# A change to a kernel

A Trainium2 kernel in raw Bass. Each change is traced through the code before it is run; then its result is given, and at the end why.

## The inputs

From the reference program:

~~~python
D_MODEL = 1024
BATCH = 1
SEQ = 1024
DEPTH = 1
DEC_BATCH = 8
DEC_SEQ = 1
PAST_LEN = 8192
PAGE_SIZE = 128
MIX_WIDTH = D_MODEL
LRU_WIDTH = (3 * MIX_WIDTH) // 8
LRU_HEADS = 6
LRU_HEAD_DIM = LRU_WIDTH // LRU_HEADS
CONV_WIDTH = 4
LRU_C = 8.0
MLSTM_WIDTH = (3 * MIX_WIDTH) // 8
MLSTM_HEADS = 4
MLSTM_HEAD_DIM = MLSTM_WIDTH // MLSTM_HEADS
MLSTM_CHUNK = 128
POOL_WIDTH = MIX_WIDTH - LRU_WIDTH - MLSTM_WIDTH
POOL_WINDOWS = (2, 4, 8, 16)
POOL_GROUPS = 4
POOL_GROUP_DIM = POOL_WIDTH // POOL_GROUPS
POOL_BUF = 15
D_FF = 4 * D_MODEL
EPS = 1e-6
IN_COLS = 2 * LRU_WIDTH + 4 * MLSTM_WIDTH + 2 * MLSTM_HEADS + POOL_WIDTH
kernel_name = "hybrid_rglru_mlstm_pool_decode_step"
~~~

The reference program's inputs, by name, type and shape:

~~~text
x_prompt: float32 [1, 1024, 1024]
x_sample: float32 [8, 1, 1024]
state_lru_h: float32 [1, 8, 384]
state_lru_conv: float32 [1, 8, 3, 384]
state_mlstm_C: float32 [1, 8, 4, 96, 96]
state_mlstm_n: float32 [1, 8, 4, 96]
state_mlstm_m: float32 [1, 8, 4]
state_pool: float32 [1, 8, 15, 256]
c_prompt: float32 [1, 1024]
c_sample: float32 [8, 1024]
norm1_g: float32 [1, 1024]
norm2_g: float32 [1, 1024]
w_ada: float32 [1, 1024, 6144]
b_ada: float32 [1, 6144]
w_in: float32 [1, 1024, 2568]
conv_w: float32 [1, 4, 384]
conv_b: float32 [1, 384]
lru_wa: float32 [1, 6, 64, 64]
lru_ba: float32 [1, 6, 64]
lru_wx: float32 [1, 6, 64, 64]
lru_bx: float32 [1, 6, 64]
lru_lam: float32 [1, 384]
mlstm_bi: float32 [1, 4]
mlstm_bf: float32 [1, 4]
mlstm_norm_g: float32 [1, 4, 96]
pool_w: float32 [1, 4, 64, 64]
pool_scale: float32 [1, 4, 64]
w_out: float32 [1, 1024, 1024]
w_ff1: float32 [1, 1024, 4096]
w_ff2: float32 [1, 4096, 1024]
final_g: float32 [1024]
~~~

## The kernel

This version passes the check below. Parts that the changes do not touch are left out, as marked.

~~~python
from contextlib import ExitStack
import numpy as np
import concourse.bass as bass
from concourse import mybir
ALU = mybir.AluOpType
ACT = mybir.ActivationFunctionType
AX_X = mybir.AxisListType.X
F32 = mybir.dt.float32
F32R = mybir.dt.float32r
P = 128
D = 1024
SEQ = 1024
DEC = 8
TOK = SEQ + DEC
CH = TOK // 3
NCH = 3
LAST = CH - DEC
KT = D // P
LRU_T = 3
ML_T = 3
POOL_T = 2
HEADS, HD = 4, 96
HV = HD + 1
# ... lines 24 to 28 left out
LC = 128
NLC = SEQ // LC
# ... lines 31 to 33 left out
NADA = 6 * KT
AH = KT // 2
NPAIR = NADA // 2
ADA_START = (0, 4, 1, 5, 2, 6, 3, 7)
ADA_FIRST = 2 * len(ADA_START)
N_MIX = 2 * LRU_T + 3 * ML_T + POOL_T
N_KQO = LRU_T + 3 * ML_T
N_OUT = KT
N_FF = FF_BLOCKS * 2 * KT
OUT_USES = 2 * KT
N_UNITS = N_MIX + OUT_USES + N_FF
RAW = 4
FUS = 4
# ... lines 47 to 53 left out
N_EARLY_W = 3
R0 = NADA - N_EARLY_W
# ... lines 56 to 63 left out
UNIT_KIND = [("k", 0), ("k", 1)] + [("xr", t) for t in range(3)] + [("k", 2)] + [("q", t) for t in range(3)] + \
# ... lines 65 to 67 left out
def unit_of(kind, t):
    return UNIT_KIND.index((kind, t))
def plan_mix():
    raws = [("ADA", i, h) for i in ADA_START for h in range(2)]
# ... lines 72 to 95 left out
    for kt in range(KT):
# ... lines 97 to 100 left out
    for kt in range(KT):
        p.append(("N", 2, kt))
        if kt in (4, 7):
# ... lines 104 to 107 left out
    after = {6: [("G1",)], 7: [("G2",)], 9: [("G3",)], 10: [("LRUC", 0)], 11: [("G4",)],
             12: [("LRUG", 0)], 13: [("LRUA", 0)], 14: [("LRUM", 0)], 15: [("LRUC", 1)],
             17: [("LRUG", 1)], 18: [("LRUA", 1)], 19: [("LRUM", 1)], 20: [("LRUC", 2)],
             22: [("LRUG", 2)], 23: [("LRUA", 2)], 24: [("LRUM", 2)], 25: [("SMA",)],
             26: [("TS",), ("LD", 0)]}
    o = 3 * N_KQO - 3 * ML_T
    for i, at in enumerate((1, 3, 5, 8, 10, 13, 16, 19)):
# ... lines 115 to 117 left out
    for at, steps in ((0, [("SMK",)]), (2, [("SMB", 0)]), (3, [("SMB", 1)]), (7, [("SMB", 2)]), (8, [("SMB", 3)]),
                      (9, [("LDO", 0)]), (10, [("SMC",), ("Y", 0)]), (12, [("Y", 1), ("POOLV", 0)]),
                      (14, [("YS",)]), (15, [("Y", 2), ("POOLV", 1)]), (16, [("Y", 3)]), (17, [("POOL", 0), ("POOLD",)]), (18, [("POOL", 1), ("Y", 4)]),
                      (19, [("Y", 5)]), (21, [("Y", 6)]), (22, [("Y", 7)])):
        after.setdefault(o + at, []).extend(steps)
    for u in range(2, N_MIX):
        for c in range(NCH):
# ... lines 125 to 127 left out
            elif u - 2 < len(pairs):
                p.append(refill(("ADA", pairs[u - 2], c - 1)))
            if c == 1 and u + 1 < N_MIX:
                p.append(refill(("W", u + 1)))
# ... lines 132 to 138 stand in the diff
def bank_uses(plan):
    count = {b: 0 for b in AUX}
    use = {}
    def add(key, bank):
        use[key] = (bank, count[bank])
        count[bank] += 1
    for s in plan:
# ... lines 146 to 154 left out
        elif k in ("G1", "G2", "G3", "G4", "Y", "YS"):
# ... lines 156 to 166 left out
        elif k == "AB":
            add(("A", s[1]), "X1")
            add(("B", s[1]), "X2")
# ... lines 170 to 183 stand in the diff
        self.sem, self.base, self.off = sem, 0, 0
    @property
    def at(self):
        return self.base + self.off
    def enter(self, i, per):
        self.before, self.per = self.at, per
# ... lines 190 to 195 left out
def plan_pieces(plan):
    out = []
    for s in plan:
        if s[0] == "N":
# ... lines 200 to 211 stand in the diff
    use = bank_uses(plan)
    pieces = plan_pieces(plan)
    full_at = {k: n for n, (k, _) in enumerate(pieces)}
    target = dict(pieces)
    P_MIX = len(pieces)
# ... lines 217 to 225 left out
    U_FF = N_MIX + OUT_USES
    SKEW = OUT_USES - N_OUT
# ... lines 228 to 233 left out
    with ExitStack() as ctx:
        SLOT = TOK * 4
# ... lines 236 to 240 left out
        def at(name, shape, off, dt=F32):
            return nc.alloc_sbuf_tensor_at(name, shape, dt, offset=off)
# ... lines 243 to 245 left out
        H_hi = new("H_hi", [P, KT, TOK], F32R)
        H_lo = new("H_lo", [P, KT, TOK], F32R)
# ... lines 248 to 250 left out
        RAWW = new("RAWW", [P, RAW, KT * P])
        W_hi = new("W_hi", [P, 2, KT * P], F32R)
        W_lo = new("W_lo", [P, 2, KT * P], F32R)
        rX = region(KT * SLOT)
        X = at("X", [P, KT, TOK], rX)
        slot = [rY + k * SLOT for k in range(2 * KT)]
        X0T = at("X0T", [P, KT, TOK], rY)
        WV_hi = at("WV_hi", [P, KT, VCOLS], slot[8], F32R)
        XR = [at(f"XR{t}", [P, SEQ + CONV - 1], slot[3 + t]) for t in range(3)]
# ... lines 260 to 265 stand in the diff
        INVS = at("INVS", [P, CH], rH + (5 + POOL_FIN) * SLOT)
        WR = [at(f"WR{u}", [P, KT * P], slot[12 + u]) for u in range(N_EARLY_W)]
        HS = [at(f"HS{t}", [P, TOK], slot[8 + t]) for t in range(3)]
        PA = [at(f"PA{j}", [P, TOK], slot[1 + j]) for j in range(2)]
        PB = [at(f"PB{j}", [P, TOK], slot[6 + j]) for j in range(2)]
# ... lines 271 to 283 left out
        NM, EX = inx("NM", [P, HEADS, LC]), inx("EX", [P, HEADS, LC])
        KW, CN = inx("KW", [P, HEADS, HD]), inx("CN", [HD, HEADS, HV])
        T1, NUM = inx("T1", [P, HEADS, HV]), inx("NUM", [P, HEADS, HV])
        HM = [inx(f"HM{b}", [P, HEADS, HD]) for b in range(4)]
        OT = inx("OT", [P, ML_T, LC])
        FU = new("FU", [P, FUS, 3 * LC])
        ST = [new(f"ST{b}", [P, TOK]) for b in range(2)]
        rN = region(14 * LC * 4)
        SQ, SS = at("SQ", [P, 2, CH], rN), at("SS", [P, TOK], rN + 2 * CH * 4)
        GT = at("GT", [P, 2, CH], rN)
# ... lines 294 to 302 left out
        SG = inx("SG", [P, 3 * ML_T, DEC])
        BDL = at("BDL", [P, 2 * LRU_T, P], slot[0])
        BDP = new("BDP", [P, POOL_T, P])
# ... lines 306 to 325 left out
        DB = [ctx.enter_context(nc.psum_tensor(f"D{c}", [P, 512], F32)) for c in range(NCH)]
        XB = {n: ctx.enter_context(nc.psum_tensor(n, [P, 512], F32)) for n in AUX}
# ... lines 328 to 333 left out
        def col(name, k=0, n=1, p0=0, p1=P):
            a = _COLS[name][0] + k
            return COLS[p0:p1, a:a + n]
# ... lines 337 to 348 left out
        def sem(name):
            return ctx.enter_context(nc.semaphore(name))
        d_full = [sem(f"dense{c}_full") for c in range(NCH)]
        d_free = [sem(f"dense{c}_free") for c in range(NCH)]
        x_full = {b: sem(f"{b}_full") for b in AUX}
        x_free = {b: sem(f"{b}_free") for b in AUX}
        raw_in = [sem(f"raw{r}_in") for r in range(RAW)]
        w_hi_ready, w_lo_ready = sem("w_hi_ready"), sem("w_lo_ready")
        full_ready = sem("full_ready")
        hi_ready, lo_ready = sem("hi_ready"), sem("lo_ready")
        sq_ready, ss_done = sem("sq_ready"), sem("ss_done")
# ... lines 360 to 384 left out
        ld_kqv = [sem(f"ld_kqv{b}") for b in range(2)]
# ... lines 386 to 395 left out
        fin_ready, out_done = sem("fin_ready"), sem("out_done")
# ... lines 397 to 428 left out
        def bank(key):
            return XB[use[key][0]]
        def wait_full(e, key):
            b, n = use[key]
            e.wait_ge(x_full[b], n + 1)
        def free(key):
            return x_free[use[key][0]]
        block = ctx.enter_context(nc.Block())
        @block.sync
        def _(sp):
# ... lines 439 to 461 left out
            for s in plan:
# ... lines 463 to 481 left out
                elif k == "D" and s[2] == NCH - 1:
                    u = s[1]
                    kind, t = UNIT_KIND[u]
# ... lines 485 to 546 left out
                    sp.dma_start(HS8[:], sy_d).then_inc(ld_y8, 16)
                elif k == "LDO":
# ... lines 549 to 556 stand in the diff
            wait_full(sp, ("A", NLC - 1))
            wait_full(sp, ("U", NLC - 1))
# ... lines 559 to 562 left out
            sp.dma_start(O["C_p"], CN[:]).then_inc(c_out, 16)
            sp.wait_ge(full_ready, full_at[("Y", NLC - 1)] + 1)
# ... lines 565 to 567 left out
            sp.dma_start(O["m_p"], MP[:]).then_inc(out_done, 16)
# ... lines 569 to 592 left out
            for kt in range(POOL_FIN, KT):
                sp.wait_ge(fin_ready, (NCH - 1) * KT + kt - POOL_FIN + 1)
                store(kt, NCH - 1)
                if kt in POOL_STORED:
                    sp.wait_ge(fin_pool, POOL_STORED.index(kt) + 1)
                    store(POOL_STORED.index(kt), NCH - 1)
            sp.wait_ge(s_out, 32)
            sp.wait_ge(out_done, 16 * (7 + NCH * KT))
        def piece_views(where, f):
            kind, kt, t0, n = where
            hi, lo = (Y_hi, Y_lo) if kind in ("Y", "Y3") else (H_hi, H_lo)
            if kind in ("Y3", "HS"):
                w = ML_T if kind == "Y3" else KT
                return hi[:, kt:kt + w, t0:t0 + n], lo[:, kt:kt + w, t0:t0 + n], \
                    FU[:, f, 0:w * n].rearrange("p (j t) -> p j t", j=w)
            return hi[:, kt, t0:t0 + n], lo[:, kt, t0:t0 + n], FU[:, f, 0:n]
# ... lines 609 to 617 stand in the diff
        def u_unit(j):
            return N_MIX - LRU_T - POOL_T + j
        def pool_windows(e, j, link):
            U, A, B = ST[u_unit(j) % 2], PA[j], PB[j]
# ... lines 622 to 634 left out
        def steps_of(paired=None):
# ... lines 636 to 642 left out
        def next_parts(paired):
            out = {}
# ... lines 645 to 651 stand in the diff
        FF_SLOT = [(P_FF + q) % FUS for q in range(PER)]
        @block.gpsimd
        def _(pool):
            def w_lo(u, raw, s, src=None):
                pool.wait_ge(w_hi_ready, u + 1)
                hi_v, lo_v = (WZ_hi[:], WZ_lo[:]) if s is None else (W_hi[:, s, :], W_lo[:, s, :])
                nc.gpsimd.tensor_tensor(lo_v, RAWW[:, raw, :] if src is None else src[:], hi_v.bitcast(F32),
                                        ALU.subtract).then_inc(w_lo_ready, 1)
            def lo(n, hi_v, lo_v, fu_v):
                pool.wait_ge(hi_ready, n + 1)
                nc.gpsimd.tensor_tensor(lo_v, fu_v, hi_v.bitcast(F32), ALU.subtract).then_inc(lo_ready, 1)
# ... lines 663 to 667 left out
            def add_square(n, c, s, square=None):
                pool.wait_ge(sq_ready, (n if square is None else square) + (N_SQ + 1))
                nc.gpsimd.tensor_tensor(SS[:, c * CH:(c + 1) * CH], SS[:, c * CH:(c + 1) * CH], SQ[:, s, :],
                                        ALU.add).then_inc(ss_done, 1)
                pool.wait_ge(ss_done, n + 1)
            nc.gpsimd.memset(SS[:], 0.0).then_inc(ss_zero, 1)
            for s in plan:
# ... lines 675 to 680 left out
                elif k == "N":
                    lo(full_at[s], *views(s))
# ... lines 683 to 695 stand in the diff
                        pool.wait_ge(d_free[c], u_unit(0) + 1)
                    pool_windows(nc.gpsimd, 0, link)
                    pool.wait_ge(u_kept, 1)
                    U = ST[u_unit(0) % 2]
                    for e, ((p0, p1), src) in enumerate(zip(HALVES, (PA[0], PB[0]))):
                        link(nc.gpsimd.tensor_scalar(src[p0:p1, 0:SEQ], src[p0:p1, 0:SEQ], col("inv_win", 0, 1, p0, p1), None, ALU.mult))
                        nc.gpsimd.tensor_tensor(U[p0:p1, 0:SEQ], src[p0:p1, 0:SEQ], U[p0:p1, 0:SEQ], ALU.subtract).then_inc(u_diff, 1)
# ... lines 703 to 705 left out
            def units(first, g, hidden=None, piece=None, square=None, paired=None):
                parts = next_parts(paired)
                for q, (j, c, _, _) in enumerate(steps_of(paired)):
                    if q in parts:
                        v = parts[q][0]
                        w_lo(g * RAW + (first + v), (first + v + R0) % RAW, (first + v) % 2)
                    if hidden is not None:
                        f = hidden * RAW + j
                        lo(piece + q, tile(Y_hi, f, c * CH, (c + 1) * CH),
                           tile(Y_lo, f, c * CH, (c + 1) * CH), FU[:, FF_SLOT[q], 0:CH])
                    if q == 5 and paired == 1:
                        w_lo(N_UNITS - 1, (N_UNITS - 1 + R0) % RAW, None)
                    if square is not None:
                        if paired != 1 or q < 6:
                            add_square(square + q, c, q % 2)
                        elif q % 2 == 0:
                            add_square(square + 6 + c, c, 0, square + q)
# ... lines 723 to 727 left out
            for k, (v, c, m) in enumerate(OUT_STEPS):
                u = N_MIX + v + 1
                if k == KT:
                    pool.wait_ge(w_lo_ready, u)
# ... lines 732 to 736 left out
            w_lo(U_FF + 1, (U_FF + 1 + R0) % RAW, (U_FF + 1) % 2)
            for c in range(1, NCH):
# ... lines 739 to 744 stand in the diff
                units(U_FF + KT, g)
            with pool.Fori(0, FF_BLOCKS - 2) as b:
# ... lines 747 to 759 left out
        def _(act):
# ... lines 761 to 765 left out
            def w_hi(u, raw, s, landed, bank=NCH - 1, uses=None, to=None):
                if raw is None:
# ... lines 768 to 774 stand in the diff
                    act.wait_ge(d_full[bank], n + 1)
                elif uses is not None:
                    act.wait_ge(d_full[bank], uses)
                nc.scalar.activation(W_hi[:, s, :] if to is None else to[:], WR[u][:] if raw is None else RAWW[:, raw, :],
                                     ACT.Copy).then_inc(w_hi_ready, 1)
            def hi(n, hi_v, fu_v):
                act.wait_ge(full_ready, n + 1)
                nc.scalar.activation(hi_v, fu_v, ACT.Copy).then_inc(hi_ready, 1)
            def hi_key(key):
                h, _, f = views(key)
                hi(full_at[key], h, f)
# ... lines 786 to 804 left out
            for s in plan:
                k = s[0]
                if k == "SQ":
                    _, c, part = s
# ... lines 809 to 814 left out
                elif k == "WV":
                    act.wait_ge(ld_wv, 16)
                    k0 = 2 * s[1]
# ... lines 818 to 837 left out
                elif k == "D":
                    _, u, c = s
# ... lines 840 to 842 left out
                    kind, t = UNIT_KIND[u]
# ... lines 844 to 895 left out
                elif k == "G3":
                    act.wait_ge(nm_ready, 1)
                    nc.scalar.activation(GR[:, R_INT, :], GR[:, R_M, :], ACT.Exp, bias=MPC[:], scale=-1.0).then_inc(int_ready, 1)
# ... lines 899 to 915 stand in the diff
                    nc.scalar.activation(SR[:, :, 2], SR[:, :, 3], ACT.Exp, scale=-1.0).then_inc(sma_e, 1)
# ... lines 917 to 922 stand in the diff
                    if q in parts:
                        w, last, use_of = parts[q]
                        w_hi(g * RAW + (first + w), (first + w + R0) % RAW, (first + w) % 2,
# ... lines 926 to 934 stand in the diff
                        w_hi(u, (u + R0) % RAW, None, 16 * ((u + R0) // RAW + 1), to=WZ_hi)
                    if square is not None:
                        act.wait_ge(d_free[bank], n)
                        if paired != 1 or q < 8:
                            act.wait_ge(ss_done, square + (q - 1))
                        elif q % 2 == 0:
                            act.wait_ge(ss_done, square + 6 + c)
                        else:
                            wait_full(act, ("SUM", c - 1))
                        nc.scalar.activation(SQ[:, q % 2, :], tile(X, g * RAW + j, c * CH, (c + 1) * CH), ACT.Square).then_inc(sq_ready, 1)
                    if between is not None and q >= 6:
                        between(q - 6)
            def out_done(v):
                k = OUT_LAST[v]
                return k % NCH, N_MIX + k // NCH + 1
            def highs(c, kts):
                for kt in kts:
                    hi_norm(*norm2_piece(c, kt), 3 * KT, kt)
# ... lines 953 to 956 left out
            for k, (v, c, m) in enumerate(OUT_STEPS):
                if c <= 1:
                    weights(N_MIX + v + 1)
                act.wait_ge(d_free[k % NCH], N_MIX + k // NCH + 1)
                if k >= 2:
                    act.wait_ge(ss_done, k - 1)
                nc.scalar.activation(SQ[:, k % 2, :], X[:, m, c * CH:(c + 1) * CH], ACT.Square).then_inc(sq_ready, 1)
                if k == KT:
                    mod_ready(act)
                    root(("NORM", 2, 0), 0)
                if k in OUT_NORM:
# ... lines 968 to 975 stand in the diff
                    c = SUM_AFTER.index(k)
                    wait_full(act, ("SUM", c))
                    nc.scalar.activation(RT[:, 0, c, :], bank(("SUM", c))[:, 0:3], ACT.Sqrt, bias=EPT[:], scale=1.0 / D
                                         ).then_inc(free(("SUM", c)), 1)
                if k == 3:
                    for kt in range(POOL_FIN):
                        nc.scalar.activation(XG[kt][:], X[:, kt, (NCH - 1) * CH:], ACT.Copy, scale=col("gf", kt)).then_inc(scaled, 1)
# ... lines 983 to 998 left out
        def _(dve):
# ... lines 1000 to 1005 left out
            def tell(ins, s, n):
                ins.then_inc(s, 1)
                dve.wait_ge(s, n)
            def slot_free(n):
                if not (isinstance(n, int) and n < FUS):
                    dve.wait_ge(lo_ready, n - (FUS - 1))
                return (n % FUS) if isinstance(n, int) else None
            def put_free(ins, key):
                tell(ins, free(key), use[key][1] + 1)
# ... lines 1015 to 1023 left out
            def modulation(key):
                j, (bk, n) = 2 * key[1], use[key]
                wait_full(dve, key)
                ps = XB[bk][:, 0:32].rearrange("p (e b) -> p e b", e=2)[:, :, 0:DEC + 1]
                put_free(V.tensor_tensor(MOD[:, j:j + 2, :], ps, wide(col("b_ada", j, 2), DEC + 1), ALU.add), key)
                if j // KT in (1, 4):
                    link(V.scalar_tensor_tensor(out=MOD[:, j:j + 2, :], in0=MOD[:, j:j + 2, :], scalar=1.0,
                                                in1=wide(col("g1" if j < 2 * KT else "g2", j % KT, 2), DEC + 1), op0=ALU.add, op1=ALU.mult))
            def normed(x, norm, kt, n, shift, scale):
                f = slot_free(n)
                c, inv = norm[-1], bank(norm)
                if kt < KT:
                    _, _, a, w = norm_target(c, kt)
                    one = V.scalar_tensor_tensor(out=FU[:, f, 0:w], in0=x[:, kt, a:a + w], scalar=MOD[:, scale + kt, 0:1],
                                                 in1=inv[:, 0:w], op0=ALU.mult, op1=ALU.mult)
                    if kt >= SHIFTED:
                        link(one)
                        one = V.tensor_scalar(FU[:, f, 0:w], FU[:, f, 0:w], MOD[:, shift + kt, 0:1], None, ALU.add)
                    one.then_inc(full_ready, 1)
                else:
                    v = FU[:, f, 0:KT * DEC].rearrange("p (k b) -> p k b", k=KT)
                    link(V.tensor_tensor(v, x[:, :, SEQ:], over(inv[:, LAST:CH], KT), ALU.mult))
                    link(V.tensor_tensor(v, v, MOD[:, scale:scale + KT, 1:], ALU.mult))
                    V.tensor_tensor(v, v, MOD[:, shift:shift + KT, 1:], ALU.add).then_inc(full_ready, 1)
            def inverse_root(norm, c):
                dve.wait_ge(root_ready, NORMS.index(norm) + 1)
                link(V.reciprocal(bank(norm)[:, 0:CH], SS[:, c * CH:(c + 1) * CH]))
# ... lines 1051 to 1062 left out
            for s in plan:
                k = s[0]
                if k == "SQ":
                    _, c, part = s
# ... lines 1067 to 1071 left out
                elif k == "NS":
                    inverse_root(s, s[1])
                elif k == "N":
                    normed(X0T, ("NS", s[1]), s[2], full_at[s], 0, KT)
# ... lines 1076 to 1083 stand in the diff
                    V.tensor_tensor(WV_lo[:, k0:k0 + 2, :], WV_raw[:, k0:k0 + 2, :], WV_hi[:, k0:k0 + 2, :].bitcast(F32), ALU.subtract).then_inc(wv_lo, 1)
                elif k == "V":
                    t = s[1]
# ... lines 1087 to 1164 left out
                elif k == "D" and UNIT_KIND[s[1]][0] == "gr":
                    _, u, c = s
                    t, n = UNIT_KIND[u][1], full_at[s]
                    dve.wait_ge(d_free[c], u + 1)
# ... lines 1169 to 1194 stand in the diff
                    put_free(V.tensor_tensor(T1[:], bank(B)[:, 0:HEADS * HV].rearrange("p (h v) -> p h v", h=HEADS),
# ... lines 1196 to 1233 stand in the diff
                    for c in range(NCH):
                        dve.wait_ge(d_free[c], u + 1)
                    U = ST[u % 2]
# ... lines 1237 to 1247 left out
                        pool_windows(V, 1, link)
                elif k == "POOLD":
                    U = ST[u_unit(1) % 2]
# ... lines 1251 to 1265 stand in the diff
                    link(V.tensor_tensor(SR[:, :, 1], SR[:, :, 1], SR[:, :, 3], ALU.subtract))
                    tell(V.tensor_tensor(SR[:, :, 0], GR[:, R_I, 0:DEC], SR[:, :, 3], ALU.subtract), sma_t, 1)
                elif k == "SMB":
# ... lines 1269 to 1307 left out
            def units(first, g, residual=None, hidden=None, piece=None, paired=None, between=None):
                for q, (j, c, bank, v) in enumerate(steps_of(paired)):
                    a, n = c * CH, g * RAW + (first - SKEW + v + 1)
                    if hidden is not None:
                        dve.wait_ge(d_free[bank], n)
                        slot_free(piece + q)
                        V.tensor_tensor(FU[:, FF_SLOT[q], 0:CH], GT[:, q % 2, :], GT[:, q % 2, :], ALU.mult).then_inc(full_ready, 1)
                        continue
                    gate, tiles = residual
                    add_residual(c, bank, n, tiles * RAW + j, tiles * RAW + (gate + j))
                    if between is not None and q >= 6:
                        between(q - 6)
# ... lines 1320 to 1328 stand in the diff
                    u = N_MIX + v + 1
                    dve.wait_ge(w_lo_ready, u)
                    dve.wait_ge(w_hi_ready, u + 1)
                    V.tensor_tensor(W_lo[:, u % 2, :], RAWW[:, (u + R0) % RAW, :], W_hi[:, u % 2, :].bitcast(F32),
                                    ALU.subtract).then_inc(w_lo_ready, 1)
                    dve.wait_ge(ld_xres[m], 16)
                add_residual(c, k % NCH, N_MIX + k // NCH + 1, m, 2 * KT + m)
                if k == KT + 1:
# ... lines 1337 to 1345 stand in the diff
                step.enter(g, 2 * RAW)
                units(U_FF + KT, g, residual=(5 * KT, g))
                step.leave(KT // RAW)
# ... lines 1349 to 1387 left out
        def _(pe):
            T = nc.tensor
            def take(key):
                b, n = use[key]
                if n:
                    pe.wait_ge(x_free[b], n)
                return XB[b]
            def done(ins, key):
                ins.then_inc(x_full[use[key][0]], 1)
# ... lines 1397 to 1408 left out
            def ada_turn(key):
# ... lines 1410 to 1412 left out
                for e in range(2):
                    one = T.matmul(ps[:, 16 * e:16 * e + DEC + 1], ADS[:, e * P:(e + 1) * P], SEL[:], start=True, stop=True)
                done(one, key)
            def sum_squares(key, c, added, upto):
# ... lines 1417 to 1430 stand in the diff
            pe.wait_ge(sel_ready, 1)
            pe.wait_ge(ones_ready, 7)
            for s in plan:
# ... lines 1434 to 1453 left out
                elif k == "D":
                    _, u, c = s
# ... lines 1456 to 1460 left out
                elif k == "DK":
                    _, u, c, k0, k1 = s
# ... lines 1463 to 1490 left out
                elif k == "LRUG":
                    t = s[1]
                    pe.wait_ge(xc_ready, t + 1)
                    pe.wait_ge(ld_bdl, 16)
                    for g in range(2):
                        for c in range(NCH):
# ... lines 1497 to 1503 stand in the diff
                            one = T.transpose(ps[0:DEC, j * P:(j + 1) * P], SG[:, w * ML_T + j, :], IDN[:])
                        done(one, ("TS", w))
                elif k == "S":
                    c = s[1]
                    b = c % 2
                    pe.wait_ge(ld_kqv[b], 16 * 3 * (c // 2 + 1))
# ... lines 1510 to 1551 left out
                elif k == "YS":
                    pe.wait_ge(ld_y8, 16)
                    ps = take(s)
                    for j in range(ML_T):
# ... lines 1556 to 1579 stand in the diff
            def ff2(b, u, p, pairs):
                with pe.Fori(*pairs) as g:
                    units(u, b * KT + g, Y_hi, Y_lo, lambda c: b * (2 * PER) + (p + NCH * (KT - 1) + c + 1))
            for k, (v, c, m) in enumerate(OUT_STEPS):
                u = N_MIX + v
                if c <= 1:
                    pe.wait_ge(w_lo_ready, u + 1)
                pe.wait_ge(lo_ready, P_MIX)
                pe.wait_ge(d_free[k % NCH], N_MIX + k // NCH)
                dense(u % 2, c, Y_hi, Y_lo, k % NCH)
# ... lines 1590 to 1597 stand in the diff
                ff2(b, U_MID + KT, P_MID, (0, KT // 2))
            ff1(0, U_LAST, (0, KT // 2))
            ff2(0, U_LAST + KT, P_LAST, (0, KT // 2 - 1))
            def column_sums(c):
                pe.wait_ge(ss_done, N_SQ + NCH * (KT - 2) + c + 1)
# ... lines 1603 to 1614 left out
            for k in range(2 * NCH):
                j, c, bank_of, v = k % 2, k // 2, k % NCH, k // NCH
                if c == 0:
# ... lines 1618 to 1624 stand in the diff
                    dense(s, c, Y_hi, Y_lo, bank_of, KT // 2, KT)
                    spread(c - 1, ("NORM", 3, c - 1))
# ... lines 1627 to 1631 left out
def kernel(**inputs):
# ... lines 1633 to 1636 left out
    def units(w):
        k, n = w.shape
        return w.reshape(k // P, P, n // P, P).transpose(2, 1, 0, 3).reshape(n // P, P, (k // P) * P)
# ... lines 1640 to 1645 left out
    ff1 = units(a["w_ff1"][0])
# ... lines 1647 to 1709 left out
~~~

## The check

Each version is built for the chip and then run in the instruction-level simulator with its race detector on. The run must end, and the outputs must be finite and agree with the reference within bounds. A version can fail by a data race, a semaphore race, a deadlock, NaN or inf, wrong values, a read of memory that it has not written, or a refusal by the build. The simulator fills memory that was never written with NaN and refuses most reads of bytes that still belong to an earlier tile.

## Change 1, to the kernel above

~~~diff
--- before.py
+++ after.py
@@ -132,7 +132,15 @@
             p.extend(after.get(3 * u + c, []))
             if u - 2 < len(pairs):
                 p.append(("ADA", pairs[u - 2], c) if c < 2 else ("ADT", pairs[u - 2]))
-    return p, raws
+    split = {"S": ("EX", "S", "SX"), "AB": ("AB", "NU", "HN", "HM"), "U": ("U", "CN"), "Y": ("Y", "YD"), "YS": ("YS", "YSD"),
+             "TS": ("TS", "TSD"), "ADT": ("ADT", "ADM")}
+    out = []
+    for s in p:
+        if s[0] == "POOL":
+            out += [(k, s[1], c) for c in range(NCH) for k in ("POOL", "POOLY")]
+        else:
+            out += [(k, *s[1:]) for k in split.get(s[0], (s[0],))]
+    return out, raws
 AUX = ["X0", "X1", "X2", "X3", "X4"]
 def dense_use(u, c):
     return ((2 * c + u) % NCH, (2 * c + u) // NCH) if u < 2 else (c, u)
@@ -170,14 +178,14 @@
         elif k == "U":
             add(s, "X0")
         elif k == "POOL":
-            for c in range(NCH):
-                add((*s, c), ("X1", "X2")[c % 2])
+            add(s, ("X1", "X2")[s[2] % 2])
     for n in (2, 3):
         for c in range(NCH):
             add(("NORM", n, c), ("X0", "X1", "X2")[c])
+    add(("FIRST",), "X3")
     for c in range(NCH):
         add(("SUM", c), "X4")
-    add(("NORM", 3, NCH), "X3")
+    add(("NORM", 3, NCH), "X4")
     return use
 class Rise:
     def __init__(self, sem):
@@ -200,12 +208,12 @@
             out.append((s, norm_target(s[1], s[2])))
         elif s[0] == "D" and UNIT_KIND[s[1]][0] == "gr":
             out.append((s, ("Y", UNIT_KIND[s[1]][1], s[2] * CH, CH)))
-        elif s[0] == "Y":
-            out.append((s, ("Y3", LRU_T, s[1] * LC, LC)))
-        elif s[0] == "YS":
-            out.append((s, ("Y3", LRU_T, SEQ, DEC)))
-        elif s[0] == "POOL":
-            out += [((*s, c), ("Y", LRU_T + ML_T + s[1], c * CH, CH)) for c in range(NCH)]
+        elif s[0] == "YD":
+            out.append((("Y", s[1]), ("Y3", LRU_T, s[1] * LC, LC)))
+        elif s[0] == "YSD":
+            out.append((("YS",), ("Y3", LRU_T, SEQ, DEC)))
+        elif s[0] == "POOLY":
+            out.append((("POOL", *s[1:]), ("Y", LRU_T + ML_T + s[1], s[2] * CH, CH)))
     return out
 def build(nc, I, O):
     plan, raw_seq = plan_mix()
@@ -260,6 +268,7 @@
         XC, RG = at("XC", [P, TOK], slot[6]), at("RG", [P, TOK], slot[7])
         IG, AG, TH = at("IG", [P, TOK], slot[11]), at("AG", [P, TOK], slot[12]), at("TH", [P, TOK], slot[13])
         BT, MU = at("BT", [P, TOK], slot[14]), at("MU", [P, TOK], slot[15])
+        WX_hi, WX_lo = (at(f"WX_{n}", [P, KT * P], slot[KT - 1 + k * KT], F32R) for k, n in enumerate(("hi", "lo")))
         WZ_hi, WZ_lo = (at(f"WZ_{n}", [P, KT * P], rH + k * SLOT, F32R) for k, n in enumerate(("hi", "lo")))
         DG = [at(f"DG{c}", [P, 3, LC], rH + (2 + c) * SLOT) for c in range(NCH)]
         XG = [at(f"XG{j}", [P, CH], rH + (5 + j) * SLOT) for j in range(POOL_FIN)]
@@ -549,8 +558,8 @@
                     for i in range(2):
                         sp.wait_ge(st_stored[i], 16 * st_count(N_KQO, i))
                     load_o(0)
-                elif k == "Y" and s[1] < NLC - 1:
-                    sp.wait_ge(full_ready, full_at[s] + 1)
+                elif k == "YD" and s[1] < NLC - 1:
+                    sp.wait_ge(full_ready, full_at[("Y", s[1])] + 1)
                     load_o(s[1] + 1)
             def load_residual(m):
                 sp.dma_start(X[:, m, :], I["x"][m * P:(m + 1) * P, :]).then_inc(ld_xres[m], 16)
@@ -609,9 +618,11 @@
         def views(key):
             return piece_views(target[key], full_at[key] % FUS)
         def norm_pieces(c):
-            return range(KT + 1 if c == NCH - 1 else KT)
+            return [KT, *range(KT)] if c == NCH - 1 else list(range(KT))
+        def norm2_at(c, kt):
+            return P_MIX + c * KT + norm_pieces(c).index(kt)
         def norm2_piece(c, kt):
-            n = P_MIX + c * KT + kt
+            n = norm2_at(c, kt)
             return n, *piece_views(norm_target(c, kt), n % FUS)
         def norm_done(c):
             return (c + 1) * KT + (c == NCH - 1)
@@ -645,7 +656,7 @@
             for p in range(2):
                 if paired != p:
                     out[6 * p] = (2 * p + 1, NCH - 1, 2 * p - 1)
-                if p != 1 or paired != 1:
+                if (p, paired) not in ((0, 0), (1, 1)):
                     out[6 * p + 5 if p == paired else 6 * p + 3] = (2 * p + 2, 1 if p == paired else NCH - 1, 2 * p + (p == paired))
             return out
         OUT_NORM = {KT + 3 + i: range(i, i + 1) for i in range(KT)}
@@ -683,13 +694,14 @@
                 elif k == "D":
                     if s in full_at:
                         lo(full_at[s], *views(s))
-                elif k in ("Y", "YS"):
-                    if k == "Y" and s[1] == 0:
+                elif k in ("YD", "YSD"):
+                    if k == "YD" and s[1] == 0:
                         pool.wait_ge(s_out, 32)
-                    lo(full_at[s], *views(s))
-                elif k == "POOL":
-                    for c in range(NCH):
-                        lo(full_at[(*s, c)], *views((*s, c)))
+                    key = (k[:-1], *s[1:])
+                    lo(full_at[key], *views(key))
+                elif k == "POOLY":
+                    key = ("POOL", *s[1:])
+                    lo(full_at[key], *views(key))
                 elif s == ("POOLV", 0):
                     pool.wait_ge(h_ready, LRU_T)
                     for c in range(NCH):
@@ -739,6 +751,7 @@
                 lows(c, norm_pieces(c))
             clear()
             pool.wait_ge(ss_zero, 3)
+            pool.wait_ge(w_lo_ready, U_FF + 3)
             for g in range(KT // RAW):
                 units(U_FF, g, hidden=g, piece=g * PER + P_FF, paired=0 if g == 0 else None)
             with pool.Fori(0, KT // RAW) as g:
@@ -768,7 +781,7 @@
                     act.wait_ge(ld_w[u], 16)
                 else:
                     act.wait_ge(raw_in[raw], landed)
-                if to is not None:
+                if to is not None and uses is None:
                     pass
                 elif uses is None and u >= 2:
                     bank, n = dense_use(u - 2, NCH - 1)
@@ -899,17 +912,16 @@
                     nc.scalar.activation(GR[:, R_W, :], GR[:, R_A, :], ACT.Exp, bias=GR[:, R_NM, LC - 1:LC]).then_inc(ga, 1)
                     act.wait_ge(gv, 4)
                     nc.scalar.activation(GR[:, R_EM, :], GR[:, R_EM, :], ACT.Exp, scale=-1.0).then_inc(ga, 1)
-                elif k == "S":
+                elif k == "EX":
                     act.wait_ge(ex_ready, s[1] + 1)
                     nc.scalar.activation(EX[:], EX[:], ACT.Exp).then_inc(ex_exp, 1)
-                elif k == "AB":
+                elif k == "HN":
                     act.wait_ge(z_ready, s[1] + 1)
                     nc.scalar.activation(SM4[:, 5, :], SM4[:, 4, :], ACT.Sqrt, bias=EPT[:], scale=1.0 / HD).then_inc(z_root, 1)
-                elif k in ("Y", "YS"):
-                    hi_key(s)
-                elif k == "POOL":
-                    for c in range(NCH):
-                        hi_key((*s, c))
+                elif k in ("YD", "YSD"):
+                    hi_key((k[:-1], *s[1:]))
+                elif k == "POOLY":
+                    hi_key(("POOL", *s[1:]))
                 elif k == "SMA":
                     act.wait_ge(sma_t, 1)
                     nc.scalar.activation(SR[:, :, 0:2], SR[:, :, 0:2], ACT.Exp).then_inc(sma_e, 1)
@@ -917,6 +929,9 @@
                 elif k == "SMC":
                     act.wait_ge(smc_z, 1)
                     nc.scalar.activation(D32[:, 5:6], D32[:, 4:5], ACT.Sqrt, bias=EPT[0:DEC * HEADS, :], scale=1.0 / HD).then_inc(smc_root, 1)
+            def relu(q, bank, n):
+                act.wait_ge(d_full[bank], n)
+                nc.scalar.activation(GT[:, q % 2, :], DB[bank][:, 0:CH], ACT.Relu).then_inc(d_free[bank], 1)
             def units(first, g, hidden=None, piece=None, square=None, paired=None, between=None):
                 parts = next_parts(paired)
                 for q, (j, c, bank, v) in enumerate(steps_of(paired)):
@@ -926,9 +941,13 @@
                              g * 16 + 16 * ((first + w + R0) // RAW + 1), last, g * RAW + (first - SKEW + use_of + 1))
                     n = g * RAW + (first - SKEW + v + 1)
                     if hidden is not None:
-                        act.wait_ge(d_full[bank], n)
-                        act.wait_ge(full_ready, piece + (q - 1))
-                        nc.scalar.activation(GT[:, q % 2, :], DB[bank][:, 0:CH], ACT.Relu).then_inc(d_free[bank], 1)
+                        if paired != 0 or q > 1:
+                            act.wait_ge(full_ready, piece + (q - 1))
+                            if paired == 0 and q == 5:
+                                act.wait_ge(d_full[bank], n)
+                                nc.scalar.activation(GT[:, q % 2, :], XB["X3"][:, 0:CH], ACT.Relu).then_inc(d_free[bank], 1)
+                            else:
+                                relu(q, bank, n)
                         hi(piece + q, tile(Y_hi, hidden * RAW + j, c * CH, (c + 1) * CH), FU[:, FF_SLOT[q], 0:CH])
                     if q == 5 and paired == 1:
                         u = N_UNITS - 1
@@ -968,8 +987,15 @@
                     highs(0, OUT_NORM[k])
             root(("NORM", 2, 1), 1)
             weights(U_FF + 1)
-            highs(1, norm_pieces(1))
+            highs(1, (0, 1))
             root(("NORM", 2, 2), 2)
+            act.wait_ge(ss_done, NCH * KT)
+            highs(1, (2,))
+            relu(0, 0, U_FF - SKEW + 1)
+            highs(1, (3, 4))
+            relu(1, 1, U_FF - SKEW + 1)
+            w_hi(U_FF + 2, (U_FF + 2 + R0) % RAW, None, 16 * ((U_FF + 2 + R0) // RAW + 1), *out_done(OUT_USES - 1), to=WX_hi)
+            highs(1, (5, 6, 7))
             highs(2, norm_pieces(2))
             def last_roots(k):
                 if k in SUM_AFTER:
@@ -1076,8 +1102,8 @@
                     if s[2] == KT - 1:
                         dve.wait_ge(full_ready, full_at[s] + 1)
                         dve.sem_inc(free(("NS", s[1])), 1)
-                elif k == "ADT":
-                    modulation(s)
+                elif k == "ADM":
+                    modulation(("ADT", s[1]))
                 elif k == "WV":
                     k0 = 2 * s[1]
                     dve.wait_ge(wv_hi, s[1] + 1)
@@ -1169,26 +1195,31 @@
                     f = slot_free(n)
                     tell(V.tensor_tensor(FU[:, f, 0:CH], GT[:, (NCH * t + c) % 2, :], HS[t][:, c * CH:(c + 1) * CH], ALU.mult),
                          full_ready, n + 1)
-                elif k == "TS":
+                elif k == "TSD":
                     for w in range(2):
                         wait_full(dve, ("TS", w))
                         put_free(V.tensor_copy(QK8[:, w, :], bank(("TS", w))[0:DEC, 0:HEADS * HD]), ("TS", w))
-                elif k == "S":
+                elif k == "EX":
                     c = s[1]
-                    dve.wait_ge(ld_kqv[c % 2], 16 * 3 * (c // 2 + 1))
                     if c == 0:
                         tell(V.memset(CN[:], 0.0), cn_ready, 1)
                         dve.wait_ge(ld_dec, 16)
                         dve.wait_ge(ld_mask, 16)
+                    else:
+                        wait_full(dve, ("A", c - 1))
                     dve.wait_ge(ld_nm, 16 * (c + 1))
                     link(V.tensor_tensor(EX[:], NM[:], wide(colh(0, c), LC), ALU.add))
                     tell(V.tensor_tensor(EX[:], EX[:], over(MASK[:], HEADS), ALU.min), ex_ready, c + 1)
+                elif k == "SX":
+                    c = s[1]
+                    if c:
+                        wait_full(dve, ("U", c - 1))
                     wait_full(dve, ("KT", c))
                     put_free(V.tensor_tensor(KW[:], heads(bank(("KT", c))[:, 0:HEADS * HD]), wide(colh(1, c), HD), ALU.mult), ("KT", c))
                     dve.wait_ge(ex_exp, c + 1)
-                    wait_full(dve, s)
-                    put_free(V.tensor_tensor(EX[:], bank(s)[:, 0:HEADS * LC].rearrange("p (h t) -> p h t", h=HEADS), EX[:], ALU.mult), s)
-                elif k == "AB":
+                    wait_full(dve, ("S", c))
+                    put_free(V.tensor_tensor(EX[:], bank(("S", c))[:, 0:HEADS * LC].rearrange("p (h t) -> p h t", h=HEADS), EX[:], ALU.mult), ("S", c))
+                elif k == "NU":
                     c = s[1]
                     A, B = ("A", c), ("B", c)
                     wait_full(dve, B)
@@ -1196,38 +1227,44 @@
                                              wide(colh(2, c), HV), ALU.mult), B)
                     wait_full(dve, A)
                     put_free(V.tensor_tensor(NUM[:], bank(A)[:, 0:HEADS * HV].rearrange("p (h v) -> p h v", h=HEADS), T1[:], ALU.add), A)
+                elif k == "HN":
+                    c = s[1]
                     den = NUM[:, :, HD]
                     link(V.scalar_tensor_tensor(out=SM4[:, 0, :], in0=den, scalar=-1.0, in1=den, op0=ALU.mult, op1=ALU.max))
                     link(V.tensor_tensor(SM4[:, 1, :], SM4[:, 0, :], colh(3, c), ALU.max))
                     link(V.reciprocal(SM4[:, 2, :], SM4[:, 1, :]))
                     if c >= 4:
-                        dve.wait_ge(x_full["X3"], use[("Y", c - 4)][1] + 1)
+                        wait_full(dve, ("Y", c - 4))
                     link(V.tensor_tensor(HM[c % 4][:], NUM[:, :, 0:HD], wide(SM4[:, 2, :], HD), ALU.mult))
                     link(V.tensor_tensor(T1[:, :, 0:HD], HM[c % 4][:], HM[c % 4][:], ALU.mult))
                     tell(V.tensor_reduce(SM4[:, 4, :], T1[:, :, 0:HD], AX_X, ALU.add), z_ready, c + 1)
+                elif k == "HM":
+                    c = s[1]
                     dve.wait_ge(z_root, c + 1)
                     link(V.reciprocal(SM4[:, 6, :], SM4[:, 5, :]))
                     tell(V.tensor_tensor(HM[c % 4][:], HM[c % 4][:], wide(SM4[:, 6, :], HD), ALU.mult), hm_ready, c + 1)
-                elif k == "U":
-                    c = s[1]
+                elif k == "CN":
+                    c, key = s[1], ("U", s[1])
+                    wait_full(dve, ("B", c))
                     link(V.tensor_tensor(CN[:], CN[:], wide(DECB[:].rearrange("p (h c) -> p h c", c=NLC + 1)[:, :, c], HV), ALU.mult))
-                    wait_full(dve, s)
-                    put_free(V.tensor_tensor(CN[:], bank(s)[0:HD, 0:HEADS * HV].rearrange("p (h v) -> p h v", h=HEADS), CN[:], ALU.add), s)
-                elif k in ("Y", "YS"):
-                    n = full_at[s]
+                    wait_full(dve, key)
+                    put_free(V.tensor_tensor(CN[:], bank(key)[0:HD, 0:HEADS * HV].rearrange("p (h v) -> p h v", h=HEADS), CN[:], ALU.add), key)
+                elif k in ("YD", "YSD"):
+                    key = (k[:-1], *s[1:])
+                    n = full_at[key]
                     f = slot_free(n)
-                    wait_full(dve, s)
-                    if k == "Y":
+                    wait_full(dve, key)
+                    if k == "YD":
                         dve.wait_ge(ld_o, 16 * (s[1] + 1))
-                    w = LC if k == "Y" else DEC
+                    w = LC if k == "YD" else DEC
                     for j in range(ML_T):
-                        o = OT[:, j, :] if k == "Y" else SG[:, 2 * ML_T + j, :]
-                        one = V.scalar_tensor_tensor(out=FU[:, f, j * w:(j + 1) * w], in0=bank(s)[:, j * w:(j + 1) * w],
+                        o = OT[:, j, :] if k == "YD" else SG[:, 2 * ML_T + j, :]
+                        one = V.scalar_tensor_tensor(out=FU[:, f, j * w:(j + 1) * w], in0=bank(key)[:, j * w:(j + 1) * w],
                                                      scalar=col("ml_g", j), in1=o, op0=ALU.mult, op1=ALU.mult)
                         if j < ML_T - 1:
                             link(one)
                     tell(one, full_ready, n + 1)
-                    dve.sem_inc(free(s), 1)
+                    dve.sem_inc(free(key), 1)
                 elif k == "POOLV":
                     j = s[1]
                     u = N_MIX - LRU_T - POOL_T + j
@@ -1251,15 +1288,13 @@
                     for e, ((p0, p1), src) in enumerate(zip(HALVES, (PA[1], PB[1]))):
                         tell(V.scalar_tensor_tensor(out=U[p0:p1, 0:SEQ], in0=src[p0:p1, 0:SEQ], scalar=col("inv_win", 1, 1, p0, p1),
                                                     in1=U[p0:p1, 0:SEQ], op0=ALU.mult, op1=ALU.subtract), u1_diff, e + 1)
-                elif k == "POOL":
-                    j = s[1]
-                    for c in range(NCH):
-                        n = full_at[(*s, c)]
-                        f = slot_free(n)
-                        wait_full(dve, (*s, c))
-                        tell(V.tensor_scalar(FU[:, f, 0:CH], bank((*s, c))[:, 0:CH], col("pool_scale", j), None, ALU.mult),
-                             full_ready, n + 1)
-                        dve.sem_inc(free((*s, c)), 1)
+                elif k == "POOLY":
+                    key = ("POOL", *s[1:])
+                    n = full_at[key]
+                    f = slot_free(n)
+                    wait_full(dve, key)
+                    tell(V.tensor_scalar(FU[:, f, 0:CH], bank(key)[:, 0:CH], col("pool_scale", s[1]), None, ALU.mult), full_ready, n + 1)
+                    dve.sem_inc(free(key), 1)
                 elif k == "SMA":
                     link(V.tensor_tensor(SR[:, :, 1], GR[:, R_LF, 0:DEC], M0[:], ALU.add))
                     link(V.tensor_tensor(SR[:, :, 3], SR[:, :, 1], GR[:, R_I, 0:DEC], ALU.max))
@@ -1320,9 +1355,9 @@
             mod_ready(dve)
             def pieces2(c, kts):
                 for kt in kts:
-                    normed(X, ("NORM", 2, c), kt, P_MIX + c * KT + kt, 3 * KT, 4 * KT)
-                if kt == norm_pieces(c)[-1]:
-                    dve.wait_ge(full_ready, P_MIX + c * KT + kt + 1)
+                    normed(X, ("NORM", 2, c), kt, norm2_at(c, kt), 3 * KT, 4 * KT)
+                if kt == KT - 1:
+                    dve.wait_ge(full_ready, norm2_at(c, kt) + 1)
                     dve.sem_inc(free(("NORM", 2, c)), 1)
             for k, (v, c, m) in enumerate(OUT_STEPS):
                 if k < KT:
@@ -1337,9 +1372,14 @@
                     inverse_root(("NORM", 2, 0), 0)
                 if k in OUT_NORM:
                     pieces2(0, OUT_NORM[k])
-            for c in range(1, NCH):
-                inverse_root(("NORM", 2, c), c)
-                pieces2(c, norm_pieces(c))
+            inverse_root(("NORM", 2, 1), 1)
+            pieces2(1, range(4))
+            inverse_root(("NORM", 2, 2), 2)
+            pieces2(1, range(4, KT))
+            dve.wait_ge(w_lo_ready, U_FF + 2)
+            dve.wait_ge(w_hi_ready, U_FF + 3)
+            V.tensor_tensor(WX_lo[:], RAWW[:, (U_FF + 2 + R0) % RAW, :], WX_hi[:].bitcast(F32), ALU.subtract).then_inc(w_lo_ready, 1)
+            pieces2(2, norm_pieces(2))
             for g in range(KT // RAW):
                 units(U_FF, g, hidden=g, piece=g * PER + P_FF, paired=0 if g == 0 else None)
             with dve.Fori(0, KT // RAW) as g:
@@ -1417,14 +1457,15 @@
                 pe.wait_ge(added, upto)
                 ps = take(key)
                 done(T.matmul(ps[:, 0:CH], ONE[:], SS[:, c * CH:(c + 1) * CH], start=True, stop=True), key)
-            def dense(s, c, hi, lo, bank, k0=0, k1=KT):
-                w_his, w_los = (WZ_hi, WZ_lo) if s is None else (W_hi[:, s, :], W_lo[:, s, :])
+            def dense(s, c, hi, lo, bank, k0=0, k1=KT, into=None):
+                w_his, w_los = s if isinstance(s, tuple) else (W_hi[:, s, :], W_lo[:, s, :])
+                out = (DB[bank] if into is None else into)[:, 0:CH]
                 for kt in range(k0, k1):
                     w_h, w_l = w_his[:, kt * P:(kt + 1) * P], w_los[:, kt * P:(kt + 1) * P]
                     a, b = c * CH, (c + 1) * CH
-                    T.matmul(DB[bank][:, 0:CH], w_h, hi[:, kt, a:b], start=(kt == 0), stop=False)
-                    T.matmul(DB[bank][:, 0:CH], w_h, lo[:, kt, a:b], start=False, stop=False)
-                    one = T.matmul(DB[bank][:, 0:CH], w_l, hi[:, kt, a:b], start=False, stop=(kt == KT - 1))
+                    T.matmul(out, w_h, hi[:, kt, a:b], start=(kt == 0), stop=False)
+                    T.matmul(out, w_h, lo[:, kt, a:b], start=False, stop=False)
+                    one = T.matmul(out, w_l, hi[:, kt, a:b], start=False, stop=(kt == KT - 1))
                 if k1 == KT:
                     one.then_inc(d_full[bank], 1)
             pe.wait_ge(c_ready, 1)
@@ -1497,7 +1538,9 @@
                             key = (*s, g, c)
                             done(T.matmul(take(key)[:, 0:CH], BDL[:, g * LRU_T + t, :], XC[:, c * CH:(c + 1) * CH], start=True, stop=True), key)
                 elif k == "TS":
-                    pe.wait_ge(d_free[NCH - 1], 3 + 2 * ML_T)
+                    for kind in ("k", "q"):
+                        d, n = dense_use(unit_of(kind, ML_T - 1), NCH - 1)
+                        pe.wait_ge(d_free[d], n + 1)
                     for w in range(2):
                         ps = take(("TS", w))
                         for j in range(ML_T):
@@ -1556,24 +1599,40 @@
                         one = T.transpose(ps[:, j * DEC:(j + 1) * DEC], HS8[:, j * P:(j + 1) * P], IDN[0:DEC, 0:DEC])
                     done(one, s)
                 elif k == "POOL":
-                    j = s[1]
-                    u = N_MIX - LRU_T - POOL_T + j
+                    _, j, c = s
+                    u = u_unit(j)
                     pe.wait_ge((u_diff, u1_diff)[j], 2)
                     pe.wait_ge(u_small, j + 1)
-                    for c in range(NCH):
-                        key = (*s, c)
-                        done(T.matmul(take(key)[:, 0:CH], BDP[:, j, :], ST[u % 2][:, c * CH:(c + 1) * CH], start=True, stop=True), key)
-            def units(first, g, hi, lo, ready, paired=False, norm_late=None):
+                    done(T.matmul(take(s)[:, 0:CH], BDP[:, j, :], ST[u % 2][:, c * CH:(c + 1) * CH], start=True, stop=True), s)
+            def first_pair():
+                for c in range(NCH):
+                    into = [None, None]
+                    for j in range(2):
+                        k = 2 * c + j
+                        if c == 0:
+                            pe.wait_ge(w_lo_ready, U_FF + j + 1)
+                        if k == 2 * NCH - 1:
+                            into[j] = take(("FIRST",))
+                        else:
+                            pe.wait_ge(d_free[k % NCH], U_FF - SKEW + k // NCH)
+                        if c == 0:
+                            pe.wait_ge(lo_ready, norm2_at(0, KT - 1) + 1)
+                            dense((U_FF + j) % 2, c, H_hi, H_lo, k % NCH)
+                        if k == 0:
+                            sum_squares(("NORM", 2, 2), 2, ss_done, NCH * KT)
+                    if c:
+                        for kt in range(KT):
+                            pe.wait_ge(lo_ready, norm2_at(c, kt) + 1)
+                            for j in range(2):
+                                dense((U_FF + j) % 2, c, H_hi, H_lo, (2 * c + j) % NCH, kt, kt + 1, into[j])
+            def units(first, g, hi, lo, ready, paired=False, spare=False):
                 for k in range(2 * NCH):
                     j, c, bank, v = (k % 2, k // 2, k % 3, k // 3) if paired else (k // 3, k % 3, k % 3, k // 3)
                     if k == 0 or k == (1 if paired else NCH):
                         pe.wait_ge(w_lo_ready, g * 2 + (first + j + 1))
                     pe.wait_ge(lo_ready, ready(c))
                     pe.wait_ge(d_free[bank], g * 2 + (first - SKEW + v))
-                    dense((first + j) % 2, c, hi, lo, bank)
-                    if norm_late is not None and k == 0:
-                        key, late_c, upto = norm_late
-                        sum_squares(key, late_c, ss_done, upto)
+                    dense((WX_hi, WX_lo) if spare and j == 0 else (first + j) % 2, c, hi, lo, bank)
             def ff1(b, u, pairs):
                 with pe.Fori(*pairs) as g:
                     units(u, b * KT + g, H_hi, H_lo, lambda c: P_MIX + norm_done(c))
@@ -1590,8 +1649,9 @@
                 if k == KT + 1:
                     sum_squares(("NORM", 2, 0), 0, ss_done, KT)
             sum_squares(("NORM", 2, 1), 1, ss_done, NCH * KT - 1)
-            units(U_FF, 0, H_hi, H_lo, lambda c: P_MIX + norm_done(c), paired=True, norm_late=(("NORM", 2, 2), 2, NCH * KT))
-            ff1(0, U_FF, (1, KT // 2))
+            first_pair()
+            units(U_FF, 1, H_hi, H_lo, lambda c: P_MIX + norm_done(c), spare=True)
+            ff1(0, U_FF, (2, KT // 2))
             ff2(0, U_FF + KT, P_FF, (0, KT // 2))
             with pe.Fori(0, FF_BLOCKS - 2) as b:
                 ff1(b, U_MID, (0, KT // 2))
@@ -1618,7 +1678,7 @@
                     pe.wait_ge(w_lo_ready, u + j + 1)
                 pe.wait_ge(lo_ready, P_LAST + NCH * (KT - 1) + c + 1)
                 pe.wait_ge(d_free[bank_of], u - SKEW + v)
-                s = None if j else u % 2
+                s = (WZ_hi, WZ_lo) if j else u % 2
                 if j == 0 and c:
                     dense(s, c, Y_hi, Y_lo, bank_of, 0, KT // 2)
                     column_sums(c - 1)
~~~

### Trace

1. Hunks in order.
 - `plan_mix`: splits plan steps into tags (`EX`/`S`/`SX`, `AB`/`NU`/`HN`/`HM`, `U`/`CN`, `Y`/`YD` and so on) and splits `POOL` per chunk.
 - `bank_uses`: adds one POOL use per step, adds `("FIRST",)` on X3, and moves `("NORM", 3, NCH)` to X4.
 - `plan_pieces`: pieces now come from `YD`, `YSD` and `POOLY`.
 - New `WX_hi`, `WX_lo` at slot[7] and slot[15].
 - SP: `load_o` keyed on `YD`.
 - `norm_pieces(2)` puts the decode piece first; `norm2_at` is new.
 - `next_parts`: the unit-2 entry is dropped for `paired == 0`.
 - Pool: retagged, plus a wait on `w_lo_ready`.
 - ACT: the `w_hi` condition, retags, `relu`, a new order in the norm tail, and a read of X3.
 - DVE: retags, the `ld_kqv` wait removed, waits on A, U and B added, and `WX_lo` produced.
 - PE: `dense` takes a tuple or `into`; TS wait, POOL per chunk, `first_pair`, `spare`, and `ff1` from 2.

2. Plan split. Each replacement is contiguous, so relative order is kept on every engine. `("POOL", j)` becomes `(POOL,j,0),(POOLY,j,0),(POOL,j,1)...`. PE unpacks `_, j, c = s`, and `add(s, ("X1","X2")[s[2] % 2])` gives X1, X2, X1 as before. Pieces keep the keys `("POOL",j,c)` and `("Y",c)`, and `k[:-1]` maps YD to Y, YSD to YS. ACT, DVE and Pool walk the same piece order.

3. Does splitting open a hazard on EX, KW or CN? EX(c) is rewritten only after `wait_full(dve, ("A", c - 1))`, the matmul that would read it. KW waits for `("U", c - 1)`. CN's scaling waits for `("B", c)`. At c=0 the first two are skipped and nothing earlier exists. The old code had one EX and one KW, with no wait that would allow S(c) ahead of AB(c-1), so these waits point at earlier PE work; at c=7 the form is the same.

4. The removed `dve.wait_ge(ld_kqv[...])`: does DVE read those loads? It reads NM (`ld_nm`), MASK (`ld_mask`) and the KT bank. PE produces that bank after its own `pe.wait_ge(ld_kqv[b], 16 * 3 * (c // 2 + 1))`. At c=0, `V.memset(CN[:], 0.0)` can now run earlier. Whether CN's or EX's bytes had an earlier tenant guarded only through that load rests on omitted lines. This remains a small risk.

5. TS wait: `unit_of("k",2)` is 5 and q2 is 8, so the waits are `d_free[2]` >= 6 and >= 9. The old constant was 3+6=9. Equal.

6. Constants: N_MIX=17, OUT_USES=16, U_FF=33, SKEW=8, so each dense bank has had 25 uses before FF. `first_pair` by hand:
 - k=0: bank 0 waits `d_free` 25. k=1: bank 1, 25. k=2: bank 2, 25.
 - k=3: bank 0, 26, given by `relu(0, 0, 26)`. k=4: bank 1, 26, given by `relu(1, 1, 26)`.
 - k=5: X3 through `take(("FIRST",))`, while `d_full[2]` goes to 27.
 ACT at q=5 waits `d_full[2]` 27, reads X3 and increments `d_free[2]` to 27. Next, `units(U_FF, 1)` waits 27+v. All three banks reach 27: bank 0 by k=0,3, bank 1 by k=1,4, bank 2 by k=2,5.

7. Do the interleaved accumulations clear each other? For c=1, banks 2 and 0 are open. For c=2, bank 1 and X3. The Trainium skill's PSUM page says a start clears written bits only in its own bank, so separate banks are safe. Only `kt == 0` starts, and `d_full` rises at `k1 == KT`.

8. X3 lifetime: FIRST neither fills nor frees X3. No later key uses X3 because NORM 3,3 moved to X4. There it is counted after SUM 0..2, whose frees come from ACT's `.then_inc(free(("SUM", c)), 1)`. If its spread follows the SUM 2 root, the count is met; the exact take is in omitted lines. Their printed neighbours, `column_sums` then `spread(c - 1, ...)`, fit.

9. Deadlock around the new tail.
 - DVE `pieces2(1, range(4))`: kt=3 is n=P_MIX+11 and needs `lo_ready` P_MIX+8, only chunk 0.
 - ACT does highs 0 and 1, then root(2,2). That needs PE's sum after dense k=0, which needs `lo_ready` P_MIX+8 and `w_lo_ready` 34. Both come without chunk 1.
 - DVE `inverse_root(2,2)` follows, then piece 4 needs low of piece 0, already converted.
 - Piece 7 needs `lo_ready` P_MIX+12, low of kt=3. ACT reaches highs(1,(3,4)) after relu(0); kt=4 is already issued by DVE.
 - relu(1) needs k=1, which needs `w_lo_ready` 35. Pool's `w_lo(U_FF + 1)` comes before its lows(1), and ACT's `weights(U_FF + 1)` comes first. No cycle.

10. GT aliases SQ at rN. Could relu overwrite a square that Pool still reads? `act.wait_ge(ss_done, NCH * KT)` precedes relu(0) and covers all 24 adds. Later, q=2 overwrites GT[0] after `full_ready` >= piece+1, which is DVE's q=0. q=0 and 1 skip the wait, having no earlier hidden read. DVE's read of GT waits `d_free[bank], n`.

11. WX. Each needs 4096 bytes and SLOT is 1032*4=4128. Slots 7 and 15 fit tile 7 of Y_hi and Y_lo if those fill slots 0..7 and 8..15; their declaration is omitted, though the names and 2*KT slots agree. The ACT write passes `uses`, so the changed `if to is not None and uses is None` falls to `act.wait_ge(d_full[bank], uses)`, the last OUT dense. DVE writes WX_lo after `w_hi_ready` 36. PE reads both in unit 35 after `w_lo_ready` 36. Tile 7 is next written by hidden g=1, j=3, unit 40, whose relu waits PE results issued after unit 35; the TensorE page says matmuls complete in program order.

12. `w_lo_ready` has two writers. Pool makes 35; DVE waits U_FF+2=35 and makes 36; Pool waits U_FF+3=36 before unit 36's low. Ordered. Raw index for unit 35: (35+45)%4=0, landed 16*(80//4+1)=336, the same formula as in `units`. With paired=0, `next_parts` gives q=6: unit 36 after bank 2 use 27, which is k=5 and the last reader of that slot. It gives q=9: unit 37 after `d_full[2]` 28, later than unit 33's last read. Unit 35 sits in WX, and `spare and j == 0` selects it; j=1 uses (33+1)%2=0, matching (33+3)%2.

13. Norm order: chunk 2 is [8,0..7]. Index 16 is the decode piece and kt=7 is index 24. The free condition `kt == KT - 1` fires last for all chunks. `first_pair` waits `norm2_at(2, kt) + 1`, >= P_MIX+18 at kt=0, so decode columns are in place. FU slots on ACT and DVE come from the same index; `hi_norm` and `lows` are partly omitted, but `norm2_piece` feeds the printed ACT use.

14. Operand rules: ACT reads PSUM X3, DVE subtracts from SBUF tiles, Pool touches no PSUM, and X3 is one bank with 344 columns. All legal.

15. Weighing: no fault was found on the printed lines. The riskiest new access is WX over Y tile 7, closed by `*out_done(OUT_USES - 1), to=WX_hi` and the changed condition in `w_hi`. The residue is the dropped `ld_kqv` wait and the unseen take of NORM 3,3 on X4. A pass is the forecast; a data race would be the first alternative.

Verdict before the run: it passes the check (chance of passing: 83 in 100).

### Result

The version passed the check.

## Why change 1 passed

A near version deadlocked:

~~~text
DeadlockException: Deadlock detected!
simulate(): machine quiescent with 16 timeline(s) still parked — deadlock:
  The program has branches, so an instruction said to be still to come may never run.
  Core 0: PE is stuck at I-9971 (Matmult, kernel.py:1672): X3_free (Sem114) is 42 and must be >= 43. Everything found on this core that adds to it has run; DVE I-4176 (EventSemaphore, just before kernel.py:1196) is the last in program order.
  Core 0: PL is stuck at I-1423 (TensorTensor, kernel.py:771): inv_kept (Sem212) is 0 and must be >= 1. ACT I-3023 (Activation, kernel.py:1023) would add 1, but ACT is stuck at it.
[cut]
~~~

From that version to this one:

~~~diff
--- before.py
+++ after.py
@@ -186,5 +186,5 @@
     for c in range(NCH):
         add(("SUM", c), "X4")
-    add(("NORM", 3, NCH), "X3")
+    add(("NORM", 3, NCH), "X4")
     return use
 class Rise:
~~~

The riskiest spot is the sixth accumulator of `first_pair`. At k=5 PE does `into[j] = take(("FIRST",))` on X3, but `dense` signals `d_full[bank]`. ACT then reads `XB["X3"][:, 0:CH]` and increments `d_free[bank]`, so no printed line raises `X3_free` for FIRST.

The deciding rule comes from the code. `bank_uses` numbers each use of a bank, and `take` waits `x_free[b]` >= that number. A key numbered after FIRST on X3 would need a free that never comes.

`add(("NORM", 3, NCH), "X4")` prevents this. FIRST becomes the last X3 use, and the late norm queues behind the SUM keys, whose frees ACT gives with `.then_inc(free(("SUM", c)), 1)`.

The near version differs only in putting that key on X3. Its message says `X3_free (Sem114) is 42 and must be >= 43`, with everything that adds to it already run. FIRST is use 42 and was admitted by 42 frees; the norm is use 43 and waits for one more. The message does not print the key, but the one-line diff ties it to the norm. Pool's park on `inv_kept` behind a stuck ACT is likely a consequence.

The trace in hindsight. The forecast was right. Step 8 decided it: FIRST "neither fills nor frees X3", and no later key uses that bank. The near version's 42 against 43 confirms this. The recounts hold: 25 earlier dense uses, 27 on all three banks before unit 35, landed 336, and norm indices 16 and 24. Step 4 left the dropped `ld_kqv` wait to omitted lines, step 8 the exact take on X4, step 11 the declaration of Y, and step 13 parts of `hi_norm` and `lows`. The pass settles these for the simulator; a chip run was not run.

To carry over. When a PSUM bank is borrowed under a counted key but drained through another semaphore, check that no later key is counted on that bank, because its wait would include a free that nobody gives.
